# A change to a kernel

A Trainium2 kernel in raw Bass. Each change is traced through the code before it is run; then its result is given, and at the end why.

## The inputs

From the reference program:

~~~python
D_MODEL = 1024
BATCH = 1
SEQ = 512
DEPTH = 2
DEC_BATCH = 8
DEC_SEQ = 1
PAST_LEN = 2048
PAGE_SIZE = 128
N_A_LAYERS = DEPTH // 2
N_B_LAYERS = DEPTH - N_A_LAYERS
H_A = 4
DK_A = D_MODEL // 2 // H_A
DV_A = D_MODEL // H_A
QK_A = H_A * DK_A
VW_A = H_A * DV_A
GATE_RANK = 16
GATE_TAU = 16.0
GLA_CHUNK = 32
IN_A = 2 * QK_A + 2 * VW_A + GATE_RANK
H_B = 8
DH_B = D_MODEL // (2 * H_B)
DV_B = 2 * DH_B
KW_B = H_B * 2 * DH_B
VW_B = H_B * DV_B
Q_BLOCK = 128
N_EXPERTS = 16
N_GROUPS = 4
EXPERTS_PER_GROUP = N_EXPERTS // N_GROUPS
TOP_K = 2
D_FF_EXPERT = D_MODEL // 2
DEEPNORM_ALPHA = (2.0 * DEPTH) ** 0.25
DEEPNORM_BETA = (8.0 * DEPTH) ** -0.25
LN_EPS = 1e-5
RMS_EPS = 1e-6
NEG_BIG = -1e30
kernel_name = 'yoco_gla_diffattn_grouped_moe_step'
~~~

The reference program's inputs, by name, type and shape:

~~~text
x_prompt: float32 [1, 512, 1024]
x_sample: float32 [8, 1, 1024]
c_prompt: float32 [1, 1024]
c_sample: float32 [8, 1024]
state_gla: float32 [1, 8, 4, 128, 256]
cache_k: float32 [160, 128, 8, 128]
cache_v: float32 [160, 128, 8, 128]
page_table: int32 [8, 16]
w_ada: float32 [2, 1024, 6144]
b_ada: float32 [2, 6144]
ln_mix_g: float32 [2, 1024]
ln_mix_b: float32 [2, 1024]
ln_ffn_g: float32 [2, 1024]
ln_ffn_b: float32 [2, 1024]
w_in_a: float32 [1, 1024, 3088]
w_gate_up_a: float32 [1, 16, 512]
b_gate_a: float32 [1, 512]
gn_a: float32 [1, 256]
w_o_a: float32 [1, 1024, 1024]
w_ada_kv: float32 [1024, 2048]
b_ada_kv: float32 [2048]
w_kv: float32 [1024, 2048]
w_q_b: float32 [1, 1024, 1024]
lam_q1: float32 [1, 64]
lam_k1: float32 [1, 64]
lam_q2: float32 [1, 64]
lam_k2: float32 [1, 64]
subln_b: float32 [1, 128]
w_o_b: float32 [1, 1024, 1024]
w_router: float32 [1024, 16]
b_router: float32 [16]
w_exp_gate: float32 [2, 16, 1024, 512]
w_exp_up: float32 [2, 16, 1024, 512]
w_exp_down: float32 [2, 16, 512, 1024]
~~~

## The kernel

This version passes the check below. Parts that the changes do not touch are left out, as marked.

~~~python
import math
from contextlib import ExitStack, nullcontext
import numpy as np
import concourse.bass as bass
from concourse import mybir
F32 = mybir.dt.float32
I32 = mybir.dt.int32
ALU = mybir.AluOpType
ACT = mybir.ActivationFunctionType
AX = mybir.AxisListType
P = 128
D = 1024
KT = D // P
SEQ, NS = 512, 8
TOK = SEQ + NS
TILES = [(i, P) for i in range(SEQ // P)] + [(SEQ // P, NS)]
NTT = len(TILES)
PAST, PAGE = 2048, 128
PAGES = PAST // PAGE
HA, DKA, DVA, CH = 4, 128, 256, 32
HB, DHB, DVB = 8, 64, 128
NE, NG, EPG, FF = 16, 4, 4, 512
DEPTH = 2
ALPHA = (2.0 * DEPTH) ** 0.25
LN_EPS, RMS_EPS, NEG = 1e-5, 1e-6, -1e30
LAM_INIT = 0.8 - 0.6 * math.exp(-0.3 * 1)
# ... lines 27 to 30 left out
MIN_PAIRS = NE // 2
LAST = SLOT_TILES + 1
NVEC = 6 * DEPTH + 2
held = []
def m_semaphore(nc, name):
    s = nc.alloc_semaphore(name=name)
    held.append(s)
    return nullcontext(s)
def free_semaphores(nc):
    nc.all_engine_barrier()
    nc.clear_and_free_semaphores(list(held))
    held.clear()
    nc.all_engine_barrier()
class Mem:
# ... lines 45 to 47 left out
def allocate(nc, ctx):
    m = Mem()
    def sb(name, shape, dt=F32):
# ... lines 51 to 58 stand in the diff
    m.mv = sb("mv", [P, NTT, 2])
    m.st6 = sb("st6", [P, 2, 6])
    m.rs = sb("rs", [P, 2, NTT])
    m.dest = sb("dest", [P, 2, NTT], I32)
    m.wts = sb("wts", [P, 2, NTT])
    m.idx = sb("idx", [P, SLOT_TILES], I32)
# ... lines 65 to 70 stand in the diff
    m.psd = lambda n: m.ps[n]
    m.modD = nc.dram_tensor("mod_rows", (NVEC, NS + 1, D), F32).ap()
# ... lines 73 to 78 left out
def view(t, off, *shape):
    n = int(np.prod(shape))
    v = t[:, off:off + n]
    if len(shape) == 2:
        return v.rearrange("p (a b) -> p a b", b=shape[1])
    if len(shape) == 3:
        return v.rearrange("p (a b c) -> p a b c", b=shape[1], c=shape[2])
    return v
def wait(eng, sem, value):
    if not isinstance(value, int) or value > 0:
        eng.wait_ge(sem, value)
def first_chunks(nc, ctx, m, name, src):
    m.wr = [view(m.W, u * 4096, KT, 512) for u in range(2)]
    return [(m.wr[c], src.rearrange("(p k) n -> p k n", k=KT)[:, :, c * 512:(c + 1) * 512],
             ctx.enter_context(m_semaphore(nc, f"{name}_w_in{c}"))) for c in range(2)]
def stage_constants(nc, ctx, m):
    s_z = ctx.enter_context(m_semaphore(nc, "const_filled"))
    s_id = ctx.enter_context(m_semaphore(nc, "ident_ok"))
    with nc.Block() as block:
        @block.gpsimd
        def _(g):
            nc.gpsimd.memset(m.ident[:, :], 0.0).then_inc(s_z, 1)
            nc.gpsimd.memset(m.ones[:, :], 1.0)
            nc.gpsimd.memset(m.mv[:, :, :], 1.0)
            nc.gpsimd.memset(m.xt[:, :, TOK:SEQ + 32], 0.0)
            g.wait_ge(s_z, 1)
            nc.gpsimd.affine_select(out=m.ident[:, :], in_=m.ident[:, :], compare_op=ALU.not_equal, fill=1.0,
                                    base=0, pattern=[[-1, P]], channel_multiplier=1).then_inc(s_id, 1)
        @block.vector
        def _(v):
            v.wait_ge(s_id, 1)
            nc.vector.tensor_reduce(out=m.fold[:, :], in_=m.ident[:, :].rearrange("p (g r) -> p r g", r=32), axis=AX.X, op=ALU.add)
def sample_parts(nc, m, bank, lhs, w):
    for k in range(KT):
        g = k % 4
        last = nc.tensor.matmul(bank[32 * g:32 * g + 32, :], lhs[:, k, :], w[:, k, :], start=(k < 4), stop=(k >= 4),
                                tile_position=(0, 32 * g))
# ... lines 116 to 164 stand in the diff
            for k in range(KT):
                last = nc.tensor.transpose(m.ps[0][:, k * 16:k * 16 + NS + 1],
                                           crow.rearrange("b (p k) -> b k p", k=KT)[:, k, :],
# ... lines 168 to 244 stand in the diff
        @block.sync
# ... lines 246 to 254 stand in the diff
                sp.dma_start(buf, src).then_inc(loaded, 16)
            if keep_rows:
                for i, r in TILES:
                    sp.wait_ge(xm_ok, i + 1)
# ... lines 259 to 261 left out
            if have < nvec == 3:
                sp.wait_ge(gate_in, 32)
        @block.vector
# ... lines 265 to 271 stand in the diff
                if i >= 2:
                    v.wait_ge(tr, i - 1)
                    if keep_rows:
                        v.wait_ge(rows_out[i % 2], 16 * (i // 2))
                nc.vector.scalar_tensor_tensor(out=xm[i % 2][0:r, :], in0=m.mod[0:r, kind, 1, :], scalar=1.0,
                                               in1=m.x[0:r, i, :], op0=ALU.add, op1=ALU.mult)
                v.drain()
                nc.vector.tensor_tensor(xm[i % 2][0:r, :], xm[i % 2][0:r, :], m.mod[0:r, kind, 0, :], ALU.add).then_inc(xm_ok, 1)
        @block.tensor
        def _(pe):
            for i, r in TILES:
                pe.wait_ge(xm_ok, i + 1)
                if i >= 2:
                    pe.wait_ge(cp, i - 1)
# ... lines 286 to 289 left out
                last.then_inc(tr, 1)
        @block.scalar
        def _(s):
            for i, r in TILES:
                s.wait_ge(tr, i + 1)
                for n in range(2):
                    last = nc.scalar.copy(m.xt[:, 4 * n:4 * n + 4, i * P:i * P + r],
                                          m.ps[4 * (i % 2) + n][:, :].rearrange("p (k t) -> p k t", t=P)[:, :, 0:r])
                last.then_inc(cp, 1)
def stage_gla_project(nc, ctx, m, a, ahead):
    sem = lambda n: ctx.enter_context(m_semaphore(nc, f"glap_{n}"))
    w_in = [loaded for _, _, loaded in ahead]
    g_in, qk_mm, qk_ev, vr_mm, v_ev, r_ev, gd_mm, gd_ev, z_mm, z_ev, ab, ex, ln = (sem(n) for n in
        ("g_in", "qk_mm", "qk_ev", "vr_mm", "v_ev", "r_ev", "gd_mm", "gd_ev", "z_mm", "z_ev", "abs", "exp", "ln"))
    sh_mm, sh_cp, sm_mm, sm_ev = (sem(n) for n in ("sh_mm", "sh_cp", "sm_mm", "sm_ev"))
    shares = m.R[:, 6144:6656]
    m.v = view(m.W, 8192, NTT, D)
    m.r = view(m.W, 13312, NTT, D)
    m.q = view(m.W, 18432, HA, TOK)
    m.k = view(m.W, 18432 + HA * TOK, HA, TOK)
    m.g = m.R[:, 0:HA * TOK]
    m.gp, m.gs = view(m.R, 0, SEQ // P, HA, P), view(m.R, HA * SEQ, HA, NS)
    t1 = m.R[:, HA * TOK:2 * HA * TOK]
    wgd = view(m.R, 2 * HA * TOK, KT, 16)
    wgu = m.R[0:16, 2 * HA * TOK + 128:2 * HA * TOK + 640]
# ... lines 315 to 325 stand in the diff
                        sp.wait_ge(vr_mm, (NTT - 1) * (c - 3))
                    sp.dma_start(m.wr[c % 2], w_src[:, :, c * 512:(c + 1) * 512]).then_inc(w_in[c % 2], 16)
# ... lines 328 to 333 left out
        def _(pe):
            for c in range(2):
                pe.wait_ge(w_in[c], 16)
                for h in range(HA):
# ... lines 338 to 340 left out
                    for k in range(KT):
                        w = m.wr[c][:, k, h * P:(h + 1) * P]
                        nc.tensor.matmul(m.ps[n % 2][:, :], w, m.xt[:, k, 0:SEQ], start=(k == 0), stop=(k == KT - 1))
# ... lines 344 to 349 stand in the diff
                nc.tensor.matmul(m.ps[0][0:16, :], wgd[:, k, :], m.xt[:, k, 0:SEQ], start=(k == 0), stop=(k == KT - 1))
# ... lines 351 to 354 left out
            for h in range(HA):
                if h >= 1:
                    pe.wait_ge(z_ev, h)
# ... lines 358 to 360 left out
            for c in range(4):
                pe.wait_ge(w_in[c % 2], 16 * (c // 2 + 2))
                wait(pe, sh_cp, c)
                sample_parts(nc, m, m.ps[0], m.xt[:, :, SEQ:SEQ + 32], m.wr[c % 2]).then_inc(sh_mm, 1)
# ... lines 365 to 374 stand in the diff
        @block.scalar
        def _(s):
            for n in range(2 * HA):
                s.wait_ge(qk_mm, n + 1)
                dst = (m.q, m.k)[n // HA]
                scale = DKA ** -0.5 if n < HA else 1.0
# ... lines 381 to 386 stand in the diff
            nc.scalar.activation(t1, t1, ACT.Exp, scale=-1.0).then_inc(ex, 1)
            s.wait_ge(ex, 1)
            nc.scalar.activation(t1, t1, ACT.Ln, bias=1.0).then_inc(ln, 1)
            for c in range(4):
                s.wait_ge(sh_mm, c + 1)
                wait(s, sm_mm, c)
                nc.scalar.copy(shares, m.ps[0][:, :]).then_inc(sh_cp, 1)
# ... lines 394 to 397 left out
                        nc.scalar.activation(m.r[:, i, (c - 2) * 512:(c - 1) * 512], m.ps[4 + n % 4][:, :], ACT.Silu).then_inc(r_ev, 1)
# ... lines 399 to 406 stand in the diff
            for h in range(HA):
                v.wait_ge(z_mm, h + 1)
                nc.vector.tensor_scalar(m.gp[:, :, h, :], m.ps[2][:, :].rearrange("p (i t) -> p i t", t=P), bg[:, h:h + 1], None, ALU.add)
                nc.vector.tensor_scalar(m.gs[:, h, :], m.ps[3][:, 0:NS], bg[:, h:h + 1], None, ALU.add).then_inc(z_ev, 1)
            for c in range(2):
                for i in range(NTT - 1):
# ... lines 413 to 418 stand in the diff
                    v.drain()
                    nc.vector.tensor_tensor(m.g, m.g, t1, ALU.subtract)
                    v.drain()
                    nc.vector.tensor_scalar(m.g, m.g, 1.0 / TAU, None, ALU.mult)
def stage_gla_prompt(nc, ctx, m, a):
    sem = lambda n: ctx.enter_context(m_semaphore(nc, f"gla_{n}"))
    fill_ok, tab_ok, zero_ok = sem("fill_ok"), sem("tab_ok"), sem("zero_ok")
    dif_ok, exp_ok, fac_ok, kl_tr, kl_ok, at_mm, at_ok, ds_mm, s_ok, o_mm, o_ev, s_out = (
        sem(n) for n in ("dif_ok", "exp_ok", "fac_ok", "kl_tr", "kl_ok", "at_mm", "at_ok", "ds_mm", "s_ok", "o_mm",
                         "o_ev", "s_out"))
# ... lines 429 to 432 left out
    def take(*shape):
        v = view(m.R, off[0], *shape)
# ... lines 435 to 440 left out
    S = [view(m.W, u * D, HA, DVA) for u in range(2)]
# ... lines 442 to 447 left out
    def odd_even(t):
        pairs = t.rearrange("p h (a b t) -> p h a b t", b=2, t=CH)
        return pairs[:, :, :, 0, :], pairs[:, :, :, 1, :]
    with nc.Block() as block:
        @block.gpsimd
        def _(g):
            nc.gpsimd.memset(reset, 1.0).then_inc(fill_ok, 1)
            nc.gpsimd.memset(tri, 1.0).then_inc(fill_ok, 1)
            g.wait_ge(fill_ok, 2)
            nc.gpsimd.memset(reset[:, :, 0:1], 0.0).then_inc(tab_ok, 1)
            nc.gpsimd.affine_select(out=tri, in_=tri, compare_op=ALU.is_ge, fill=0.0, base=0, pattern=[[1, P]],
                                    channel_multiplier=-1).then_inc(tab_ok, 1)
        @block.vector
        def _(v):
# ... lines 462 to 500 left out
            def state(i):
                v.wait_ge(ds_mm, i + 1)
                for h in range(HA):
                    new, ds = S[(i + 1) % 2][:, h, :], m.ps[4 + h // 2][:, (h % 2) * DVA:(h % 2 + 1) * DVA]
# ... lines 505 to 615 left out
        def _(sp):
            most = 2 * MIN_PAIRS * P
            sp.dma_start(m.yD[most:SLOTS, :].rearrange("(t p) n -> p t n", p=P),
                         m.lnr[:, 0:1, :].to_broadcast([P, (SLOTS - most) // P, D])).then_inc(y_fill, 16)
            sp.wait_ge(y_fill, 16)
            sp.wait_ge(s_ok, NTL)
            sp.dma_start(a["s_prompt"].rearrange("l b h k v -> k (l b h) v"), S[0]).then_inc(s_out, 16)
            sp.wait_ge(s_out, 16)
def stage_gla_sample(nc, ctx, m, a):
    sem = lambda n: ctx.enter_context(m_semaphore(nc, f"glas_{n}"))
# ... lines 626 to 628 left out
    st = view(m.W, 0, NS * HA, DVA)
# ... lines 630 to 633 left out
    src = a["state_gla"].rearrange("l b h k v -> k (l b h) v")
    dst = a["s_sample"].rearrange("l b h k v -> k (l b h) v")
    with nc.Block() as block:
        @block.sync
        def _(sp):
            for n in range(NS // 2):
                c = slice(2 * n * HA, 2 * (n + 1) * HA)
                sp.dma_start(st[:, c, :], src[:, c, :]).then_inc(st_in[n], 16)
            for b in range(NS):
                sp.wait_ge(s_ok, b + 1)
                sp.dma_start(dst[:, b * HA:(b + 1) * HA, :], st[:, b * HA:(b + 1) * HA, :]).then_inc(o_out, 16)
            sp.wait_ge(o_out, 16 * NS)
        @block.gpsimd
        def _(g):
            nc.gpsimd.memset(sel, 0.0).then_inc(sel_ok, 1)
            g.wait_ge(sel_ok, 1)
            nc.gpsimd.affine_select(out=sel.rearrange("r (b n) -> r b n", n=P), in_=sel.rearrange("r (b n) -> r b n", n=P),
                                    compare_op=ALU.not_equal, fill=1.0, base=0, pattern=[[-1, NS], [0, P]],
                                    channel_multiplier=1).then_inc(dg_ok, 1)
        @block.scalar
        def _(s):
            nc.scalar.activation(eg, m.gs, ACT.Exp).then_inc(eg_ok, 1)
# ... lines 656 to 676 left out
        def _(pe):
# ... lines 678 to 687 left out
            for b in range(NS):
# ... lines 689 to 691 left out
                for h in range(HA):
                    last = nc.tensor.matmul(m.ps[4 + h][32 * h:32 * h + NS, 0:DVA], qsel[:, h, b * NS:(b + 1) * NS],
# ... lines 694 to 704 stand in the diff
    shares = [m.R[:, 3 * D + 512 * n:3 * D + 512 * (n + 1)] for n in range(2)]
    ss = m.R[:, 5 * D:5 * D + NTT * groups].rearrange("p (i g) -> p i g", g=groups)
    w = view(m.W, 0, KT, D)
    order = [TILES[-1]] + TILES[:-1]
    ln = LayerNorm(nc, ctx, m, name)
    with nc.Block() as block:
        @block.sync
# ... lines 712 to 717 stand in the diff
        def _(g):
            for i, r in order:
                ln.offset(g, i, r)
        @block.scalar
        def _(s):
            def transposed(s, n):
                i, r = order[n]
                s.wait_ge(tr, n + 1)
                for c in range(2):
                    last = nc.scalar.copy(m.xt[:, 4 * c:4 * c + 4, i * P:i * P + r],
                                          m.ps[2 * (n % 2) + c][:, :].rearrange("p (k t) -> p k t", t=P)[:, :, 0:r])
                last.then_inc(cp, 1)
            s.wait_ge(eps_ok, 1)
            for n, (i, r) in enumerate(order):
                s.wait_ge(sq_ok, n + 1)
                nc.scalar.activation(ss[0:r, i, :], ss[0:r, i, :], ACT.Sqrt, scale=1.0 / width, bias=m.small[0:r, 500:501]).then_inc(sd_ok, 1)
# ... lines 734 to 747 left out
        def _(v):
            nc.vector.memset(m.small[:, 500:501], RMS_EPS)
            nc.vector.memset(m.small[:, 501:502], LN_EPS).then_inc(eps_ok, 1)
# ... lines 751 to 761 left out
            for n, (i, r) in enumerate(order):
# ... lines 763 to 766 left out
                row = m.v[0:r, i, :].rearrange("p (g w) -> p g w", g=groups)
                nc.vector.tensor_tensor(row, row, gn[0:r, :].unsqueeze(1).to_broadcast([r, groups, width]), ALU.mult)
                v.drain()
                last = nc.vector.tensor_tensor(row, row, ss[0:r, i, :].unsqueeze(2).to_broadcast([r, groups, width]), ALU.mult)
                if gate_r:
# ... lines 772 to 777 stand in the diff
                ln.mixed(v, i, r, [m.ps[b] for b in banks]).then_inc(ev, 1)
# ... lines 779 to 783 left out
        def _(pe):
            def transpose(n):
                i, r = order[n]
                pe.wait_ge(row_ok, n + 1)
                wait(pe, cp, n - 1)
# ... lines 789 to 792 left out
                last.then_inc(tr, 1)
            def project(n):
                i, r = order[n]
                pe.wait_ge(cp, n + 1)
                wait(pe, ev, n - 1)
# ... lines 798 to 818 left out
class LayerNorm:
    def __init__(self, nc, ctx, m, name):
        sem = lambda n: ctx.enter_context(m_semaphore(nc, f"{name}_ln_{n}"))
        self.nc, self.m = nc, m
        self.var_ok, self.sd_ok, self.bias_ok, self.scaled = (sem(n) for n in ("var_ok", "sd_ok", "bias_ok", "scaled"))
        self.gained, self.done = sem("gained"), sem("done")
        self.tiles = self.sds = self.scales = self.offsets = 0
# ... lines 826 to 858 left out
    def scalar(self, s, i, r):
# ... lines 860 to 864 left out
        nc.scalar.activation(m.x[0:r, i, :], m.x[0:r, i, :], ACT.Identity, scale=m.rs[0:r, 0, i:i + 1],
                             bias=m.rs[0:r, 1, i:i + 1]).then_inc(self.scaled, 1)
# ... lines 867 to 870 left out
def load_expert(sp, m, weights, tile, u, free=None):
    e = tile if isinstance(tile, int) else sp.value_load(m.texp[0:1, tile], min_val=0, max_val=NE - 1)
    for name, buf, source, loaded, k in weights:
# ... lines 874 to 877 left out
def stage_route(nc, ctx, m, l, a, weights):
    sem = lambda n: ctx.enter_context(m_semaphore(nc, f"route{l}_{n}"))
    w_in, ln_in, tab, mm, ev, sel_ok, rk_mm, hot_ok, idx_mm, tri_ok = (sem(n) for n in
        ("w_in", "ln_in", "tab", "mm", "ev", "sel_ok", "rk_mm", "hot_ok", "idx_mm", "tri_ok"))
# ... lines 882 to 888 left out
    shares = take(1, SEQ + 32)[:, 0, :]
    before = take(NTT + 1, NE)
# ... lines 891 to 904 left out
    NJ = 2 * NTT
    tok, tile0, row0 = take(1, NTT)[:, 0, :], take(1, SLOT_TILES + 1)[:, 0, :], take(1, P)[:, 0, :]
    slot, row = take(2, NTT), take(1, NJ)[:, 0, :]
# ... lines 908 to 911 left out
        def _(sp):
            sp.dma_start(wr[:, :, 0:NE], a["w_router"].rearrange("(p k) n -> p k n", k=KT)).then_inc(w_in, 16)
            sp.dma_start(br, a["b_router"].partition_broadcast(P)).then_inc(w_in, 16)
            sp.dma_start(m.lnr[:, 0, :], a["ln_ffn_g"][l].partition_broadcast(P)).then_inc(ln_in, 16)
            sp.dma_start(m.lnr[:, 1, :], a["ln_ffn_b"][l].partition_broadcast(P)).then_inc(ln_in, 16)
            load_expert(sp, m, weights, 0, 0)
            load_expert(sp, m, weights[0:2], 1, 1)
            sp.wait_ge(ln_in, 32)
# ... lines 920 to 965 left out
        def _(s):
            s.wait_ge(sh_mm, 1)
            nc.scalar.copy(shares[:, 0:SEQ], m.ps[0][:, :]).then_inc(sh_cp, 1)
            s.wait_ge(ev, 1)
            nc.scalar.activation(E, L, ACT.Exp).then_inc(ex_ok, 1)
# ... lines 971 to 1097 left out
def stage_experts(nc, ctx, m, l, weights):
    sem = lambda n: ctx.enter_context(m_semaphore(nc, f"moe{l}_{n}"))
    x_in, y_out = ([sem(f"{n}{u}") for u in range(2)] for n in ("x_in", "y_out"))
    x_tr, x_cp, gu_mm, zeroed, e_ok, h_ok, h_tr, h_cp, d_mm, y_v, y_s = (sem(n) for n in
        ("x_tr", "x_cp", "gu_mm", "zeroed", "e_ok", "h_ok", "h_tr", "h_cp", "d_mm", "y_v", "y_s"))
    NT = SLOT_TILES
# ... lines 1104 to 1116 left out
        pairs = eng.value_load(m.texp[0:1, NT:NT + 1], min_val=0, max_val=NT // 2 - MIN_PAIRS) + MIN_PAIRS
# ... lines 1118 to 1125 left out
    with nc.Block() as block:
# ... lines 1127 to 1149 left out
        def _(pe):
# ... lines 1151 to 1173 left out
            def down(u, n, wd_value, full):
# ... lines 1175 to 1178 left out
                def product(a):
                    for k in range(FT):
                        for c in range(2):
                            at = 64 * (a if c == 0 else 1 - a)
                            last = nc.tensor.matmul(psy[c][at:at + 64, :], ht[u][:, k, 64 * (1 - a):64 * (2 - a)],
                                                    wd[u][:, k, c * 512:(c + 1) * 512],
                                                    start=(k == 0), stop=(k == FT - 1), tile_position=(0, at))
                    return last
                both_halves(d_mm, full, product)
            def step(i, u, t):
# ... lines 1189 to 1195 left out
                def product(a):
                    for k in range(KT):
                        for ps, w, at in ((psg, wg, 64 * a), (psu, wu, 64 * (1 - a))):
                            last = nc.tensor.matmul(ps[at:at + 64, :], xgt[u][:, k, 64 * a:64 * (a + 1)], w[u][:, k, :],
                                                    start=(k == 0), stop=(k == KT - 1), tile_position=(0, at))
                    return last
# ... lines 1202 to 1211 left out
            pairs = tiles(pe, step)
# ... lines 1213 to 1216 left out
        def _(s):
# ... lines 1218 to 1235 left out
            def step(i, u, t):
# ... lines 1237 to 1249 left out
            pairs = tiles(s, step)
# ... lines 1251 to 1253 left out
        def _(v):
# ... lines 1255 to 1257 left out
            last.then_inc(zeroed, 1)
# ... lines 1259 to 1262 left out
            def step(i, u, t):
                n = 2 * i + u
                v.wait_ge(e_ok, n + 1)
                if t is None or t >= 2:
                    v.wait_ge(h_tr, n - 1)
                V.tensor_tensor(hs[u], es[u], psu[:, :], ALU.mult).then_inc(h_ok, 1)
                if t != 0:
# ... lines 1270 to 1283 stand in the diff
                if i >= 2:
                    g.wait_ge(f_ok, i - 1)
                for c in range(2):
                    g.indirect_dma_start(out=y[i % 2][c][0:r, :], out_offset=None, in_=m.yD,
                                         in_offset=bass.IndirectOffsetOnAxis(ap=m.dest[0:r, c, i:i + 1], axis=0)
# ... lines 1289 to 1294 left out
        def _(v):
            nc.vector.memset(m.small[:, 501:502], LN_EPS).then_inc(w_ok, 1)
# ... lines 1297 to 1308 left out
        def _(s):
# ... lines 1310 to 1314 left out
            weigh(*TILES[0])
            for i, r in TILES:
# ... lines 1317 to 1324 stand in the diff
            if stores is not None:
                for i, r in TILES:
                    sp.wait_ge(ln.done, i + 1)
                    dst = (stores[0].rearrange("b t n -> (b t) n")[i * P:(i + 1) * P, :] if i < NTT - 1
# ... lines 1329 to 1342 stand in the diff
    mm, ev, out, mod_in = sem("mm"), sem("ev"), sem("stored"), sem("next_mod_in")
    sh_mm, sh_cp, sm_mm, sm_ev = (sem(n) for n in ("sh_mm", "sh_cp", "sm_mm", "sm_ev"))
    shares = m.R[:, 6144:6656]
    m.kk = view(m.W, 13312, NTT, D)
    m.vv = view(m.W, 18432, NTT, D)
    w_src = a["w_kv"].rearrange("(p k) n -> p k n", k=KT)
    with nc.Block() as block:
        @block.sync
        def _(sp):
            modulation_rows(sp, m, next_vec, 0, 3, mod_in)
            for c in range(2, 4):
                sp.wait_ge(mm, (NTT - 1) * (c - 1))
                sp.dma_start(m.wr[c % 2], w_src[:, :, c * 512:(c + 1) * 512]).then_inc(w_in[c % 2], 16)
            for j, (t, name) in enumerate(((m.kk, "k"), (m.vv, "v"))):
                sp.wait_ge(ev, 2 * (NTT - 1) * (j + 1))
# ... lines 1358 to 1362 left out
            sp.wait_ge(mod_in, 32)
# ... lines 1364 to 1380 left out
        def _(s):
            for c in range(4):
                s.wait_ge(sh_mm, c + 1)
                wait(s, sm_mm, c)
                nc.scalar.copy(shares, m.ps[0][:, :]).then_inc(sh_cp, 1)
                s.wait_ge(sm_mm, c + 1)
                nc.scalar.copy((m.kk, m.vv)[c // 2][0:NS, NTT - 1, (c % 2) * 512:(c % 2 + 1) * 512],
                               m.ps[1][0:NS, :]).then_inc(sm_ev, 1)
        @block.vector
        def _(v):
            for c in range(4):
                for i in range(NTT - 1):
                    n = c * (NTT - 1) + i
                    v.wait_ge(mm, n + 1)
                    nc.vector.tensor_copy((m.kk, m.vv)[c // 2][:, i, (c % 2) * 512:(c % 2 + 1) * 512],
                                          m.ps[4 + n % 4][:, :]).then_inc(ev, 1)
def stage_queries(nc, ctx, m, a, ahead):
    sem = lambda n: ctx.enter_context(m_semaphore(nc, f"q_{n}"))
    w_in = [loaded for _, _, loaded in ahead]
    mm, ev, smm, sev, qs_out, l_in, l_sum, l_exp, l_row, l_mm, tab0, tab1, tab2, tab3 = (sem(n) for n in
# ... lines 1401 to 1415 left out
    shares = m.R[:, 7168:7680]
# ... lines 1417 to 1425 left out
        def _(sp):
            for n, name in enumerate(("lam_q1", "lam_q2", "lam_k1", "lam_k2")):
                sp.dma_start(lrow[:, n * DHB:(n + 1) * DHB], a[name]).then_inc(l_in, 16)
            sp.dma_start(m.pt, a["page_table"].rearrange("b j -> (b j)").unsqueeze(0)).then_inc(pt_in, 16)
            sp.wait_ge(pt_in, 16)
            sp.wait_ge(sev, 2)
            sp.dma_start(m.qsD, qs).then_inc(qs_out, 16)
            sp.wait_ge(qs_out, 16)
# ... lines 1434 to 1519 left out
def stage_attention(nc, ctx, m, a):
    sem = lambda n: ctx.enter_context(m_semaphore(nc, f"at_{n}"))
# ... lines 1522 to 1541 left out
    ct = [m.R[:, base + 4128 + 512 * u:base + 4128 + 512 * (u + 1)] for u in range(2)]
# ... lines 1543 to 1557 left out
    S, BT, lw = view(m.W, o1, NP, C), m.bt, m.lw
# ... lines 1559 to 1574 left out
    with nc.Block() as block:
# ... lines 1576 to 1626 left out
            def body(b):
                g.wait_ge(q_in, 16 * b + 16)
                for n, j in enumerate(g_pages):
                    g.wait_ge(k_in[j % RING], 16 * (PAGES // RING) * b + 16 * (j // RING + 1))
                    wait(g, ks_ok, NP * b + (g_pages[n - 2] + 1 - (NP if n < 2 else 0)))
                    G.tensor_tensor(g_prod[n % 2], kp[j % RING], qb, ALU.mult).then_inc(pp_ok, 1)
# ... lines 1633 to 1778 left out
        def _(v):
# ... lines 1780 to 1794 left out
            def unit(b, i):
                st = isinstance(b, int)
# ... lines 1797 to 1830 left out
            def body(b):
                st = isinstance(b, int)
# ... lines 1833 to 1860 left out
                V.tensor_tensor(S, S, MISC[:, P:P + C].unsqueeze(1).to_broadcast([P, NP, C]), ALU.subtract).then_inc(sh_ok, 1)
# ... lines 1862 to 1866 left out
                V.tensor_copy(lw[:, :, 0:C], lsum.unsqueeze(1).to_broadcast([P, GRP, C])).then_inc(l_ok, 1)
# ... lines 1868 to 1877 left out
OUTS = [("y_prompt", (1, SEQ, D)), ("y_sample", (NS, 1, D)), ("s_prompt", (1, 1, HA, DKA, DVA)),
        ("s_sample", (1, NS, HA, DKA, DVA)), ("k_prompt", (1, SEQ // PAGE, PAGE, HB, 2 * DHB)),
        ("v_prompt", (1, SEQ // PAGE, PAGE, HB, DVB)), ("k_sample", (NS, 1, HB, 2 * DHB)),
        ("v_sample", (NS, 1, HB, DVB))]
def build(nc, a):
    held.clear()
# ... lines 1884 to 1902 stand in the diff
        stage_shared_kv(nc, ctx, m, a, w_first, 6)
        w_first = first_chunks(nc, ctx, m, "q", a["w_q_b"][0])
        stage_modulate(nc, ctx, m, "mix1", 6, 3, have=3, ahead=w_first)
# ... lines 1906 to 1918 stand in the diff
    from concourse import mybir as _mybir
# ... lines 1920 to 1931 left out
~~~

## The check

Each version is built for the chip and then run in the instruction-level simulator with its race detector on. The run must end, and the outputs must be finite and agree with the reference within bounds. A version can fail by a data race, a semaphore race, a deadlock, NaN or inf, wrong values, a read of memory that it has not written, or a refusal by the build. The simulator fills memory that was never written with NaN and refuses most reads of bytes that still belong to an earlier tile.

## Change 1, to the kernel above

~~~diff
--- before.py
+++ after.py
@@ -51,8 +51,9 @@
         return ctx.enter_context(nc.sbuf_tensor(name, shape, dt))
     m.x = sb("x_res", [P, NTT, D])
     m.xt = sb("xt", [P, KT, SEQ + 32])
-    m.mod = sb("mod", [P, 2, 3, D])
-    m.lnr = sb("lnr", [P, 2, D])
+    m.M = sb("arena_m", [P, 8 * D])
+    m.mod = m.M[:, 0:6 * D].rearrange("p (s v n) -> p s v n", v=3, n=D)
+    m.lnr = view(m.M, 6 * D, 2, D)
     m.ident = sb("ident", [P, P])
     m.ones = sb("ones", [P, P])
     m.fold = sb("fold", [P, 32])
@@ -65,6 +66,7 @@
     m.texp = sb("texp", [1, SLOT_TILES + 1], I32)
     m.full = sb("full", [1, SLOT_TILES], I32)
     m.small = sb("small", [P, 512])
+    m.ct = view(m.small, 224, KT, 32)
     m.W = sb("arena_w", [P, 24576])
     m.R = sb("arena_r", [P, 9984])
     m.ps = [ctx.enter_context(nc.psum_tensor(f"ps{i}", [P, 512], F32)) for i in range(8)]
@@ -116,49 +118,79 @@
     return last
 def sample_sum(nc, m, bank, shares):
     return nc.tensor.matmul(bank[0:32, :], m.fold[:, :], shares, start=True, stop=True)
-def stage_ada(nc, ctx, m, a):
+class Ada:
+    COLS = 4 * 512
+    STEPS = KT // 2
+    def __init__(self, nc, ctx, m, a, name, groups, bufs, bias, rows, banks):
+        sem = lambda n: ctx.enter_context(m_semaphore(nc, f"{name}_ada_{n}"))
+        self.nc, self.m, self.groups = nc, m, groups
+        self.bufs = [view(b, 0, 2, self.COLS) for b in bufs]
+        self.bias, self.rows, self.banks = bias, rows, banks
+        self.w_in = [sem(f"w_in{u}") for u in range(len(bufs))]
+        self.b_in, self.used, self.mm, self.ev = (sem(n) for n in ("b_in", "used", "mm", "ev"))
+        self.stored = [sem(f"stored{u}") for u in range(len(rows))]
+        self.src = []
+        for v in groups:
+            l, w, b = ((v // 6, a["w_ada"], a["b_ada"]) if v < 6 * DEPTH else (None, a["w_ada_kv"], a["b_ada_kv"]))
+            c0 = (v - 6 * (DEPTH if l is None else l)) * D
+            w, b = (w, b) if l is None else (w[l], b[l])
+            self.src.append((w.rearrange("(p k) n -> p k n", k=KT)[:, :, c0:c0 + self.COLS], b[c0:c0 + self.COLS]))
+    def load(self, sp, s):
+        n, q, u = s // self.STEPS, s % self.STEPS, s % len(self.bufs)
+        if q == 0:
+            wait(sp, self.mm, n)
+            sp.dma_start(self.bias, self.src[n][1].unsqueeze(0)).then_inc(self.b_in, 16)
+        wait(sp, self.used, s - len(self.bufs) + 1)
+        sp.dma_start(self.bufs[u], self.src[n][0][:, 2 * q:2 * q + 2, :]).then_inc(self.w_in[u], 16)
+    def product(self, pe, s):
+        n, q, u = s // self.STEPS, s % self.STEPS, s % len(self.bufs)
+        bank = self.banks[n % len(self.banks)]
+        pe.wait_ge(self.w_in[u], 16 * (s // len(self.bufs) + 1))
+        if q == 0:
+            wait(pe, self.ev, n - len(self.banks) + 1)
+            pe.wait_ge(self.b_in, 16 * n + 16)
+            for g in range(4):
+                self.nc.tensor.matmul(bank[32 * g:32 * g + 32, :], self.m.ones[0:1, 0:32], self.bias[:, 512 * g:512 * g + 512],
+                                      start=True, stop=False, tile_position=(0, 32 * g))
+        for k in range(2):
+            for g in range(4):
+                last = self.nc.tensor.matmul(bank[32 * g:32 * g + 32, :], self.m.ct[:, 2 * q + k, :],
+                                             self.bufs[u][:, k, 512 * g:512 * g + 512], start=False,
+                                             stop=(q == self.STEPS - 1 and k == 1), tile_position=(0, 32 * g))
+        last.then_inc(self.used, 1)
+        if q == self.STEPS - 1:
+            pe.wait_ge(self.used, s + 1)
+            pe.nop().then_inc(self.mm, 1)
+    def evacuate(self, eng, copy, n):
+        u = n % len(self.rows)
+        eng.wait_ge(self.mm, n + 1)
+        wait(eng, self.stored[u], 64 * (n // len(self.rows)))
+        copy(self.rows[u], self.banks[n % len(self.banks)][:, :]).then_inc(self.ev, 1)
+    def store(self, eng, n):
+        eng.wait_ge(self.ev, n + 1)
+        for g in range(4):
+            eng.dma_start(self.m.modD[self.groups[n] + g // 2, :, (g % 2) * 512:(g % 2 + 1) * 512],
+                          self.rows[n % len(self.rows)][32 * g:32 * g + NS + 1, :]).then_inc(self.stored[n % len(self.rows)], 16)
+    def finish(self, eng):
+        for u in range(len(self.rows)):
+            wait(eng, self.stored[u], 64 * ((len(self.groups) + len(self.rows) - 1 - u) // len(self.rows)))
+def stage_ada(nc, ctx, m, a, load_x, ahead):
     sem = lambda n: ctx.enter_context(m_semaphore(nc, n))
-    c_in, ct_ps, ct_ok = sem("ada_c_in"), sem("ada_ct_ps"), sem("ada_ct_ok")
-    w_in = [sem(f"ada_w_in{u}") for u in range(2)]
-    b_in = [sem(f"ada_b_in{u}") for u in range(2)]
-    mm, ev, copied, summed = (sem(f"ada_{n}") for n in ("mm", "ev", "copied", "summed"))
-    st = [sem(f"ada_stored{u}") for u in range(2)]
+    c_in, ct_ps, ct_ok, zeroed = sem("c_in"), sem("ct_ps"), sem("ct_ok"), sem("ct_zeroed")
     crow = m.R[0:NS + 1, 0:D]
-    ct = view(m.R, D, KT, 32)
-    shares = m.R[:, 6 * D:7 * D]
-    w = [view(m.W, u * KT * D, KT, D) for u in range(2)]
-    brow = [m.R[0:NS + 1, (2 + u) * D:(3 + u) * D] for u in range(2)]
-    out = [m.R[0:NS + 1, (4 + u) * D:(5 + u) * D] for u in range(2)]
-    pw = [a["w_ada"][l].rearrange("(p k) (v n) -> v p k n", k=KT, n=D) for l in range(DEPTH)]
-    pw.append(a["w_ada_kv"].rearrange("(p k) (v n) -> v p k n", k=KT, n=D))
-    pb = [a["b_ada"][l].rearrange("(v n) -> v n", n=D) for l in range(DEPTH)]
-    pb.append(a["b_ada_kv"].rearrange("(v n) -> v n", n=D))
-    parts = [(0, 0, 3), (1, 6, 3), (2, 12, 1)]
+    ada = Ada(nc, ctx, m, a, "mix0", [0], [m.W[:, (2 + u) * 4096:(3 + u) * 4096] for u in range(4)], m.R[0:1, D:3 * D],
+              [m.R[:, 3 * D:3 * D + 512]], [m.ps[1]])
     with nc.Block() as block:
         @block.sync
         def _(sp):
             sp.dma_start(crow[0:NS, :], a["c_sample"]).then_inc(c_in, 16)
             sp.dma_start(m.R[NS:NS + 1, 0:D], a["c_prompt"]).then_inc(c_in, 16)
-            def load(src, i, u, n2):
-                sp.dma_start(w[u], pw[src][bass.ds(2 * i + u, 1)].rearrange("a p k n -> p (a k) n")).then_inc(w_in[u], 16)
-                sp.dma_start(brow[u], pb[src][bass.ds(2 * i + u, 1)].to_broadcast([NS + 1, D])).then_inc(b_in[u], 16)
-            for src, v0, pairs in parts:
-                if src == 0:
-                    for u in range(2):
-                        load(src, 0, u, 0)
-                lo = 1 if src == 0 else 0
-                def body(i):
-                    for u in range(2):
-                        sp.wait_ge(mm, 2 * i + (v0 + u - 1))
-                        sp.wait_ge(ev, 2 * i + (v0 + u - 1))
-                        load(src, i, u, 0)
-                if pairs - lo > 1:
-                    with sp.Fori(lo, pairs) as i:
-                        body(i)
-                else:
-                    body(lo)
-            for u in range(2):
-                sp.wait_ge(st[u], 16 * NVEC // 2)
+            for q in range(Ada.STEPS):
+                ada.load(sp, q)
+            sp.dma_start(m.x[:, 0:NTT - 1, :], load_x[0].rearrange("b (i p) n -> p (b i) n", p=P)).then_inc(load_x[2], 16)
+            sp.dma_start(m.x[0:NS, NTT - 1, :], load_x[1].rearrange("b s n -> (b s) n")).then_inc(load_x[2], 16)
+            for buf, src, loaded in ahead:
+                sp.dma_start(buf, src).then_inc(loaded, 16)
         @block.tensor
         def _(pe):
             pe.wait_ge(c_in, 32)
@@ -168,77 +200,25 @@
                                            m.ident[0:NS + 1, 0:NS + 1])
             last.then_inc(ct_ps, 1)
             pe.wait_ge(ct_ok, 1)
-            def body(i, v0):
-                for u in range(2):
-                    pe.wait_ge(w_in[u], 16 * i + 8 * v0 + 16)
-                    for n in range(2):
-                        last = sample_parts(nc, m, m.ps[n], ct, w[u][:, :, n * 512:(n + 1) * 512])
-                    last.then_inc(mm, 1)
-                    pe.wait_ge(copied, 2 * i + (v0 + u + 1))
-                    if not (v0 == 0 and u == 0 and isinstance(i, int) and i == 0):
-                        pe.wait_ge(ev, 2 * i + (v0 + u))
-                    for n in range(2):
-                        last = sample_sum(nc, m, m.ps[2 + n], shares[:, n * 512:(n + 1) * 512])
-                    last.then_inc(summed, 1)
-            for src, v0, pairs in parts:
-                if src == 0:
-                    body(0, 0)
-                    with pe.Fori(1, pairs) as i:
-                        body(i, v0)
-                elif pairs > 1:
-                    with pe.Fori(0, pairs) as i:
-                        body(i, v0)
-                else:
-                    body(0, v0)
+            for q in range(Ada.STEPS):
+                ada.product(pe, q)
         @block.vector
         def _(v):
-            nc.vector.memset(ct, 0.0)
-            v.drain()
+            nc.vector.memset(m.ct, 0.0).then_inc(zeroed, 1)
+            v.wait_ge(zeroed, 1)
             v.wait_ge(ct_ps, 1)
-            nc.vector.tensor_copy(ct[:, :, 0:NS + 1], m.ps[0][:, 0:16 * KT].rearrange("p (k c) -> p k c", c=16)[:, :, 0:NS + 1]).then_inc(ct_ok, 1)
-            def body(i, v0):
-                for u in range(2):
-                    v.wait_ge(summed, 2 * i + (v0 + u + 1))
-                    v.wait_ge(b_in[u], 16 * i + 8 * v0 + 16)
-                    if not (v0 == 0 and isinstance(i, int) and i == 0):
-                        v.wait_ge(st[u], 16 * i + 8 * v0)
-                    for n in range(2):
-                        c = slice(n * 512, (n + 1) * 512)
-                        last = nc.vector.tensor_tensor(out[u][:, c], m.ps[2 + n][0:NS + 1, :], brow[u][:, c], ALU.add)
-                    last.then_inc(ev, 1)
-            body(0, 0)
-            with v.Fori(1, 3) as i:
-                body(i, 0)
-            with v.Fori(0, 3) as i:
-                body(i, 6)
-            body(0, 12)
+            nc.vector.tensor_copy(m.ct[:, :, 0:NS + 1], m.ps[0][:, 0:16 * KT].rearrange("p (k c) -> p k c", c=16)[:, :, 0:NS + 1]).then_inc(ct_ok, 1)
         @block.scalar
         def _(s):
-            def copy(v):
-                s.wait_ge(mm, v + 1)
-                if not isinstance(v, int):
-                    s.wait_ge(summed, v)
-                for n in range(2):
-                    last = nc.scalar.copy(shares[:, n * 512:(n + 1) * 512], m.ps[n][:, :])
-                last.then_inc(copied, 1)
-            def store(v, u):
-                s.wait_ge(ev, v + 1)
-                s.dma_start(m.modD[bass.ds(v, 1)].rearrange("a b n -> (a b) n"), out[u]).then_inc(st[u], 16)
-            copy(0)
-            with s.Fori(0, NVEC // 2 - 1) as i:
-                for u in range(2):
-                    copy(2 * i + u + 1)
-                    store(2 * i + u, u)
-            s.wait_ge(summed, NVEC - 1)
-            copy(NVEC - 1)
-            for v in (NVEC - 2, NVEC - 1):
-                store(v, v % 2)
+            ada.evacuate(s, nc.scalar.copy, 0)
+            ada.store(s, 0)
+            ada.finish(s)
 def modulation_rows(sp, m, vec, v0, v1, done):
     sp.dma_start(m.mod[0:NS, 1, v0:v1, :], m.modD[vec + v0:vec + v1, 0:NS, :].rearrange("v b n -> b v n")).then_inc(done, 16)
     sp.dma_start(m.mod[:, 0, v0:v1, :], m.modD[vec + v0:vec + v1, NS, :].partition_broadcast(P)).then_inc(done, 16)
-def stage_modulate(nc, ctx, m, name, vec, nvec, have=0, load_x=None, keep_rows=False, ahead=()):
+def stage_modulate(nc, ctx, m, name, vec, nvec, have=0, x_in=None, keep_rows=False, ahead=()):
     sem = lambda n: ctx.enter_context(m_semaphore(nc, f"{name}_{n}"))
-    mod_in, gate_in, x_in, xm_ok, tr, cp = (sem(n) for n in ("mod_in", "gate_in", "x_in", "xm_ok", "transposed", "copied"))
+    mod_in, gate_in, xm_ok, tr, cp = (sem(n) for n in ("mod_in", "gate_in", "xm_ok", "transposed", "copied"))
     rows_out = [sem(f"rows_out{u}") for u in range(2)]
     xm = [m.R[:, u * D:(u + 1) * D] for u in range(2)]
     with nc.Block() as block:
@@ -246,9 +226,6 @@
         def _(sp):
             if not have:
                 modulation_rows(sp, m, vec, 0, 2, mod_in)
-            if load_x is not None:
-                sp.dma_start(m.x[:, 0:NTT - 1, :], load_x[0].rearrange("b (i p) n -> p (b i) n", p=P)).then_inc(x_in, 16)
-                sp.dma_start(m.x[0:NS, NTT - 1, :], load_x[1].rearrange("b s n -> (b s) n")).then_inc(x_in, 16)
             if have < nvec == 3:
                 modulation_rows(sp, m, vec, 2, 3, gate_in)
             for buf, src, loaded in ahead:
@@ -265,7 +242,7 @@
         def _(v):
             if not have:
                 v.wait_ge(mod_in, 32)
-            if load_x is not None:
+            if x_in is not None:
                 v.wait_ge(x_in, 32)
             for i, r in TILES:
                 kind = i // (NTT - 1)
@@ -315,11 +292,16 @@
     gd = m.R[0:16, 2 * HA * TOK + 640:2 * HA * TOK + 640 + TOK]
     bg = m.small[:, 0:HA]
     w_src = a["w_in_a"][0].rearrange("(p k) n -> p k n", k=KT)
+    ada = Ada(nc, ctx, m, a, "glap", [2, 4, 12, 6], [m.M[:, u * 4096:(u + 1) * 4096] for u in range(2)], m.R[0:1, 7680:7680 + Ada.COLS],
+              [m.R[:, 6656 + 512 * u:7168 + 512 * u] for u in range(2)], [m.ps[6], m.ps[7], m.ps[2], m.ps[3]])
     with nc.Block() as block:
         @block.sync
         def _(sp):
-            for c in range(6):
+            ada_next = {2: range(0, 5), 3: range(5, 9), 4: range(9, 13), 5: range(13, 16)}
+            for c in range(1, 6):
                 if c >= 2:
+                    for step in ada_next[c]:
+                        ada.load(sp, step)
                     if c - 2 < 2:
                         sp.wait_ge(qk_mm, HA * (c - 1))
                     else:
@@ -344,6 +326,7 @@
                         last = nc.tensor.matmul(m.ps[2 + n % 2][:, 0:NS], w, m.xt[:, k, SEQ:TOK],
                                                 start=(k == 0), stop=(k == KT - 1))
                     last.then_inc(qk_mm, 1)
+                    ada.product(pe, n)
             pe.wait_ge(g_in, 48)
             pe.wait_ge(qk_ev, 2 * HA)
             for k in range(KT):
@@ -365,10 +348,14 @@
                 for i in range(NTT - 1):
                     n = c * (NTT - 1) + i
                     wait(pe, *((v_ev, n - 3) if n - 4 < 2 * (NTT - 1) else (r_ev, n - 3 - 2 * (NTT - 1))))
+                    if n == 2:
+                        pe.wait_ge(ada.ev, 2)
                     for k in range(KT):
                         last = nc.tensor.matmul(m.ps[4 + n % 4][:, :], m.xt[:, k, i * P:(i + 1) * P],
                                                 m.wr[c % 2][:, k, :], start=(k == 0), stop=(k == KT - 1))
                     last.then_inc(vr_mm, 1)
+                    if c < 2:
+                        ada.product(pe, 2 * HA + n)
                 pe.wait_ge(sh_cp, c + 1)
                 wait(pe, sm_ev, c)
                 sample_sum(nc, m, m.ps[1], shares).then_inc(sm_mm, 1)
@@ -381,6 +368,9 @@
                 nc.scalar.activation(dst[:, n % HA, 0:SEQ], m.ps[n % 2][:, :], ACT.Copy, scale=scale)
                 nc.scalar.activation(dst[:, n % HA, SEQ:TOK], m.ps[2 + n % 2][:, 0:NS], ACT.Copy,
                                      scale=scale).then_inc(qk_ev, 1)
+                if n == HA:
+                    ada.store(s, 0)
+            ada.store(s, 1)
             s.wait_ge(z_ev, HA)
             nc.scalar.activation(t1, m.g, ACT.Abs).then_inc(ab, 1)
             s.wait_ge(ab, 1)
@@ -399,8 +389,13 @@
                 s.wait_ge(sm_mm, c + 1)
                 nc.scalar.activation((m.v, m.r)[c // 2][0:NS, NTT - 1, (c % 2) * 512:(c % 2 + 1) * 512], m.ps[1][0:NS, :],
                                      (ACT.Copy, ACT.Silu)[c // 2]).then_inc(sm_ev, 1)
+                if 1 <= c <= 2:
+                    ada.store(s, 1 + c)
+            ada.finish(s)
         @block.vector
         def _(v):
+            for n in range(2):
+                ada.evacuate(v, nc.vector.tensor_copy, n)
             v.wait_ge(gd_mm, 1)
             nc.vector.tensor_copy(gd[:, 0:SEQ], m.ps[0][0:16, :])
             nc.vector.tensor_copy(gd[:, SEQ:TOK], m.ps[1][0:16, 0:NS]).then_inc(gd_ev, 1)
@@ -413,6 +408,7 @@
                     n = c * (NTT - 1) + i
                     v.wait_ge(vr_mm, n + 1)
                     nc.vector.tensor_copy(m.v[:, i, c * 512:(c + 1) * 512], m.ps[4 + n % 4][:, :]).then_inc(v_ev, 1)
+                ada.evacuate(v, nc.vector.tensor_copy, 2 + c)
                 if c == 1:
                     v.wait_ge(ln, 1)
                     nc.vector.tensor_scalar(m.g, m.g, 0.0, None, ALU.min)
@@ -694,11 +690,11 @@
                                             st[:, b * HA + h, :], start=(b == 0), stop=(b == NS - 1),
                                             tile_position=(0, 32 * h))
             last.then_inc(o_mm, 1)
-def stage_mix_output(nc, ctx, m, name, groups, gain, gate_r, factor, w_o, next_vec):
+def stage_mix_output(nc, ctx, m, name, groups, gain, gate_r, factor, w_o, ln_rows, gate_vec, next_vec):
     sem = lambda n: ctx.enter_context(m_semaphore(nc, f"{name}_{n}"))
     gn_in, w_in, eps_ok, sq_ok, sd_ok, row_ok, tr, cp, mm, ev, sh_mm, sh_cp = (sem(n) for n in
         ("gn_in", "w_in", "eps_ok", "sq_ok", "sd_ok", "row_ok", "tr", "cp", "mm", "ev", "sh_mm", "sh_cp"))
-    mod_in = sem("next_mod_in")
+    mod_in, ln_in, gate_in = sem("next_mod_in"), sem("ln_in"), sem("gate_in")
     width = D // groups
     gn = m.R[:, 0:width]
     sq = [m.R[:, (1 + u) * D:(2 + u) * D] for u in range(2)]
@@ -712,6 +708,10 @@
         def _(sp):
             sp.dma_start(gn, gain.partition_broadcast(P)).then_inc(gn_in, 16)
             sp.dma_start(w, w_o.rearrange("(p k) n -> p k n", k=KT)).then_inc(w_in, 16)
+            if gate_vec is not None:
+                modulation_rows(sp, m, gate_vec - 2, 2, 3, gate_in)
+            for n, row in enumerate(ln_rows):
+                sp.dma_start(m.lnr[:, n, :], row.partition_broadcast(P)).then_inc(ln_in, 16)
             modulation_rows(sp, m, next_vec, 0, 2, mod_in)
             sp.wait_ge(mod_in, 32)
         @block.gpsimd
@@ -772,6 +772,9 @@
                     v.drain()
                     last = nc.vector.tensor_tensor(m.v[0:r, i, :], m.v[0:r, i, :], m.r[0:r, i, :], ALU.mult)
                 last.then_inc(row_ok, 1)
+            v.wait_ge(ln_in, 32)
+            if gate_vec is not None:
+                v.wait_ge(gate_in, 32)
             for n, (i, r) in enumerate(order):
                 v.wait_ge(mm, n + 1)
                 banks = (6, 7) if n == 0 else (4, 5) if n % 2 else (6, 7)
@@ -1270,14 +1273,21 @@
                     y_copy(1 - u, n - 1, 16 * (i + u - 1))
             pairs = tiles(v, step)
             y_copy(1, 2 * pairs - 1, 16 * (pairs - 1))
-def stage_combine(nc, ctx, m, l, stores=None, next_vec=None):
+def stage_combine(nc, ctx, m, l, a, stores=None, next_vec=None, ada_groups=()):
     sem = lambda n: ctx.enter_context(m_semaphore(nc, f"comb{l}_{n}"))
     y_in = [sem(f"y_in{u}") for u in range(2)]
     mod_in = sem("next_mod_in")
     w_ok, y1_ok, f_ok, out = sem("w_ok"), sem("y1_ok"), sem("f_ok"), sem("stored")
     y = [[m.R[:, (2 * u + c) * D:(2 * u + c + 1) * D] for c in range(2)] for u in range(2)]
     ln = LayerNorm(nc, ctx, m, f"comb{l}")
+    ada = ada_groups and Ada(nc, ctx, m, a, f"comb{l}", ada_groups, [m.W[:, u * 4096:(u + 1) * 4096] for u in range(4)],
+                             m.R[0:1, 7 * D:9 * D], [m.R[:, 4 * D + 512 * u:4 * D + 512 * (u + 1)] for u in range(2)],
+                             [m.ps[0], m.ps[1]])
     with nc.Block() as block:
+        @block.tensor
+        def _(pe):
+            for step in range(len(ada_groups) * Ada.STEPS):
+                ada.product(pe, step)
         @block.gpsimd
         def _(g):
             for i, r in TILES:
@@ -1317,8 +1327,15 @@
                 if i + 1 < NTT:
                     weigh(*TILES[i + 1])
                 ln.scalar(s, i, r)
+            for n in range(len(ada_groups)):
+                ada.evacuate(s, nc.scalar.copy, n)
+                ada.store(s, n)
+            if ada_groups:
+                ada.finish(s)
         @block.sync
         def _(sp):
+            for step in range(len(ada_groups) * Ada.STEPS):
+                ada.load(sp, step)
             if next_vec is not None:
                 modulation_rows(sp, m, next_vec, 0, 2, mod_in)
                 sp.wait_ge(mod_in, 32)
@@ -1329,14 +1346,6 @@
                            else stores[1].rearrange("b s n -> (b s) n"))
                     sp.dma_start(dst, m.x[0:r, i, :]).then_inc(out, 16)
                 sp.wait_ge(out, 16 * NTT)
-def stage_ln_rows(nc, ctx, m, name, g, b):
-    s_in = ctx.enter_context(m_semaphore(nc, f"{name}_in"))
-    with nc.Block() as block:
-        @block.sync
-        def _(sp):
-            sp.dma_start(m.lnr[:, 0, :], g.partition_broadcast(P)).then_inc(s_in, 16)
-            sp.dma_start(m.lnr[:, 1, :], b.partition_broadcast(P)).then_inc(s_in, 16)
-            sp.wait_ge(s_in, 32)
 def stage_shared_kv(nc, ctx, m, a, ahead, next_vec):
     sem = lambda n: ctx.enter_context(m_semaphore(nc, f"kv_{n}"))
     w_in = [loaded for _, _, loaded in ahead]
@@ -1884,19 +1893,21 @@
     with ExitStack() as ctx:
         m = allocate(nc, ctx)
         stage_constants(nc, ctx, m)
-        stage_ada(nc, ctx, m, a)
         w_first = first_chunks(nc, ctx, m, "glap", a["w_in_a"][0])
-        stage_modulate(nc, ctx, m, "mix0", 0, 3, load_x=(a["x_prompt"], a["x_sample"]), ahead=w_first)
-        stage_ln_rows(nc, ctx, m, "lnm0", a["ln_mix_g"][0], a["ln_mix_b"][0])
+        x_in = ctx.enter_context(m_semaphore(nc, "x_in"))
+        stage_ada(nc, ctx, m, a, (a["x_prompt"], a["x_sample"], x_in), w_first)
+        stage_modulate(nc, ctx, m, "mix0", 0, 2, x_in=x_in)
         stage_gla_project(nc, ctx, m, a, w_first)
         stage_gla_prompt(nc, ctx, m, a)
         stage_gla_sample(nc, ctx, m, a)
-        stage_mix_output(nc, ctx, m, "glao", HA, a["gn_a"][0], True, 1.0, a["w_o_a"][0], 3)
+        stage_mix_output(nc, ctx, m, "glao", HA, a["gn_a"][0], True, 1.0, a["w_o_a"][0],
+                         (a["ln_mix_g"][0], a["ln_mix_b"][0]), 2, 3)
+        free_semaphores(nc)
         stage_modulate(nc, ctx, m, "ffn0", 3, 3, have=2, keep_rows=True)
         weights = expert_weights(nc, ctx, m, 0, a)
         stage_route(nc, ctx, m, 0, a, weights)
         stage_experts(nc, ctx, m, 0, weights)
-        stage_combine(nc, ctx, m, 0, next_vec=12)
+        stage_combine(nc, ctx, m, 0, a, next_vec=12, ada_groups=(8, 10))
         free_semaphores(nc)
         w_first = first_chunks(nc, ctx, m, "kv", a["w_kv"])
         stage_modulate(nc, ctx, m, "kvm", 12, 2, have=2, ahead=w_first)
@@ -1906,13 +1917,13 @@
         stage_queries(nc, ctx, m, a, w_first)
         stage_attention(nc, ctx, m, a)
         free_semaphores(nc)
-        stage_ln_rows(nc, ctx, m, "lnm1", a["ln_mix_g"][1], a["ln_mix_b"][1])
-        stage_mix_output(nc, ctx, m, "diffo", HB, a["subln_b"][0], False, 1.0 - LAM_INIT, a["w_o_b"][0], 9)
+        stage_mix_output(nc, ctx, m, "diffo", HB, a["subln_b"][0], False, 1.0 - LAM_INIT, a["w_o_b"][0],
+                         (a["ln_mix_g"][1], a["ln_mix_b"][1]), None, 9)
         stage_modulate(nc, ctx, m, "ffn1", 9, 3, have=2, keep_rows=True)
         weights = expert_weights(nc, ctx, m, 1, a)
         stage_route(nc, ctx, m, 1, a, weights)
         stage_experts(nc, ctx, m, 1, weights)
-        stage_combine(nc, ctx, m, 1, stores=(a["y_prompt"], a["y_sample"]))
+        stage_combine(nc, ctx, m, 1, a, stores=(a["y_prompt"], a["y_sample"]))
 def kernel(**inputs):
     import numpy as _np
     import concourse.bacc as _bacc
~~~

### Trace

1. Inventory, in diff order.
- `allocate`: `m.mod` and `m.lnr` become views of `m.M` (8192 columns, the same bytes in total). `m.ct` becomes `m.small` columns 224 to 479.
- `stage_ada` becomes class `Ada`, 2048 columns per group, four steps of two k. The first stage does group 0 only, in `ps[1]`, and also loads `x` and the first weights.
- `stage_modulate`: the x load is replaced by a wait on `x_in`.
- `stage_gla_project`: groups 2, 4, 12, 6 on `ps[6], ps[7], ps[2], ps[3]`, weights in `m.M`, rows and bias in `m.R`. Chunks 1 to 5 remain on SP.
- `stage_mix_output`: loads of the LN rows and the gate row. `stage_combine`: groups 8 and 10 in `ps[0]`, `ps[1]`.
- `stage_ln_rows` removed; `build` adds one `free_semaphores`.

2. Do the groups fill every `modD` row before it is read? Group v fills rows v and v+1. Group 0 gives 0 and 1 for mix0; 2, 4, 12, 6 give 2 to 7 and 12, 13; 8 and 10 give 8 to 11. Reads follow: gate row 2, then 3 and 4, 5, 12 and 13, then 6 to 8 in the kv stage, 9 and 10, 11. Row 8 comes from combine 0, whose `ada.finish(s)` precedes the kv stage. For v = 12, `l` is None and `c0` is 0. All rows are covered.

3. `stage_ada` by hand. Buffers are `m.W` columns 8192 to 24575 and the first chunks take 0 to 8191, so they are disjoint. In `m.R`, crow takes 0 to 1023, bias 1024 to 3071, rows 3072 to 3583. Loads s = 0 to 3 have `used` targets of at most 0. Product 0 waits `w_in` 16 and `b_in` 16. The bias matmuls start one quadrant each, so the four `start=True` clear separate zero regions, and `start=False` follows. All 128 partitions are written before the copy.

4. Is the `pe.nop().then_inc(self.mm, 1)` an early signal? The Trainium skill says an increment on a trailing nop is no completion signal. Here `pe.wait_ge(self.used, s + 1)` stands before it, and `used` is attached to the last matmul, while matmuls complete in program order. The nop is safe.

5. `x_in`: two DMAs give 32, and the vector engine waits for 32 in mix0. The LN rows' removed wait is replaced by `v.wait_ge(ln_in, 32)` ahead of `ln.mixed`; the gate row gets `gate_in` 32. The y fill in `stage_gla_prompt` now reads `m.lnr` bytes that hold Ada weights: written and finite, though how the fill rows are used is not printed.

6. Space in `stage_gla_project`: g and t1 end at 4160, wgd at 4288, wgu at 4800, gd at 5320; shares 6144 to 6655, rows 6656 to 7679, bias 7680 to 9727 of 9984. They are disjoint. `m.M` was last read in mix0, a finished block.

7. Can SP and PE block each other there? SP loads 0 to 4; load(4) needs `mm` 1 and `used` 3, which PE reaches after step 3 at n = 3. Chunk 2 then needs `qk_mm` 4. Loads 5 to 8: load(8) needs `mm` 2 and `used` 7, reached at n = 7. Loads 9 to 12 need at most `used` 11 and `mm` 3, reached by vr n = 3, which uses chunk 2, already issued. Loads 13 to 15 need at most `used` 14, reached at vr n = 5 on chunk 3. `finish` wants 64*(5//2) = 128 and 64*(4//2) = 128, and each slot gets two stores of 64. There is no cycle.

8. Banks 6 and 7: groups 0 and 1 (steps 0 to 7) run in the qk loop, which uses banks 0 to 3. The vr loop reaches bank 6 at n = 2, where `pe.wait_ge(ada.ev, 2)` covers both banks.

9. Banks 2 and 3: group index 2 begins at `ada.product(pe, 2 * HA + n)` with vr n = 0, that is step 8, into `ps[2]`. Who touched `ps[2]` last? The vector engine, in the z loop: `nc.vector.tensor_scalar(m.gp[:, :, h, :], m.ps[2][:, :]...`, then `m.ps[3][:, 0:NS]` with `z_ev`. For h = 3 this read is confirmed by `z_ev` 4, not by `z_ev` 3.

10. Does PE know `z_ev` 4 before step 8? In the z loop it waits `pe.wait_ge(z_ev, h)`, so 3 at most. Next are `w_in[0]` 32, `wait(pe, sh_cp, 0)` (skipped), the sample parts into `ps[0]`, the vr matmul for n = 0 with a `v_ev` target of -3 (skipped), then `product(8)`. Its waits are `w_in[0]` 16*5 = 80, `b_in` 48, and `ev` with target 2-4+1 = -1 (skipped).

11. Could the DMA waits carry the order through SP? Load 8 waits `mm` 2 and `used` 7, both PE increments. Chunk 2 waits `qk_mm` 4. Neither passes through the vector engine's z reads. `ada.ev` 2 at n = 2 comes from evacuations placed before the z loop in vector order. The first wait that implies `z_ev` 4 is `pe.wait_ge(sh_cp, c + 1)`, since the scalar engine has passed `s.wait_ge(z_ev, HA)`; it stands after steps 8 to 11.

12. So the bias matmul of step 8 writes all four quadrants of `ps[2]` while the h = 3 read may still be running. The Trainium skill treats a TensorE write with a VectorE read in one bank and quadrant as a collision. Lines 358 to 360 after the z wait are left out. The earlier version did not touch banks 2 and 3 again in this block, so it needed no `z_ev` 4 there, but those lines are unseen. Bank 3 (step 12) is ordered by `sh_cp` 1.

13. Remaining places. Combine 0: y takes `m.R` 0 to 4095, rows 4096 to 5119, bias 7168 to 9215; the buffers lie in `m.W`; `evacuate` follows `mm`. Whether hidden stages write `m.small` 224 to 479 before combine 0 is not printed. In combine 1 `ada_groups` is empty and every loop is void. The new `free_semaphores` comes after the waits on the new DMAs.

14. Weighing: the only fault on printed lines is the unordered pair on `ps[2]`, the step 8 matmuls against the vector read for h = 3. DMA latency may keep them apart in time, but no semaphore orders them, and a race detector is expected to object. The forecast is a data race, with the unseen lines as the main doubt.

Verdict before the run: it fails with a data race (chance of passing: 27 in 100).

### Result

The version failed with a data race.

~~~text
PsumBankConflict: PSUM bank conflict (core 0): PE WRITE(ps2) and the earlier DVE READ(ps2) both use PSUM bank 2, partitions 0-31, and nothing orders them: the earlier instruction is DVE instruction #24 and engine PE is only synchronized with DVE instructions through #23.
Prior Instruction I-976 : DVE TensorScalarPtr wait:S[glap_z_mm]>=4 out=[dt.float32@arena_r_set+384:[[9984, 128], [512, 4], [1, 128]]] in=[dt.float32@ps2_set:[[512, 128], [1, 512]], dt.float32@small_set+3:[[512, 128], [1, 1]]] op0=AluOpType.add reverse0=False op1=AluOpType.bypass reverse1=False apply_transpose=False is_tensor_scalar_addr=False is_scalar_tensor_tensor=False is_tensor_tensor_scan=False negate_second_output=False 
Current Instruction I-610 :  PE Matmult wait:S[glap_ada_b_in]>=48 out=[dt.float32@ps2_set:[[512, 32], [1, 512]]] in=[dt.float32@arena_r_set+7680:[[9984, 1], [1, 512]], dt.float32@ones_set:[[128, 1], [1, 32]]] start_tensor_calc=True stop_tensor_calc=False tile_size=(32, 32) tile_position=(0, 0) 
~~~

## Trying a fix

Steps 9 to 12 found this fault: PE instruction I-610 is the step 8 bias matmul (`glap_ada_b_in` 48), and DVE #24 is I-976, the h = 3 read of `ps2`. PE is synchronized only through #23, so it needs `z_ev` at `HA` first.

~~~diff
--- before.py
+++ after.py
@@ -356,4 +356,6 @@
                     last.then_inc(vr_mm, 1)
                     if c < 2:
+                        if n == 0:
+                            pe.wait_ge(z_ev, HA)
                         ada.product(pe, 2 * HA + n)
                 pe.wait_ge(sh_cp, c + 1)
~~~

The increment that brings `z_ev` to 4 sits on the h = 3 read of `ps[3]`, which follows the `ps[2]` read in vector order, so the wait covers both banks. All four z matmuls precede it on PE and the vector engine's z loop needs nothing later, so no cycle arises. The remaining doubt is left-out code: a later use of `m.small` columns 224 to 479 or of the arenas could show a second fault. A pass is likely. Chance of passing: 83 in 100.

The patched version passed the check.

The pass confirms that the new wait orders the `ps[2]` pair and that the check reports nothing further. The patched version was not run on a chip. The patch cures the fault and keeps the whole change; it gives up the overlap of step 8 with the vector engine's h = 3 reads. `All four z matmuls` rests on lines 358 to 360, left out; per h the printed reads take two banks, `ps[2]` and `ps[3]`.

## Why change 1 failed

The deciding rule, that PE and vector accesses to one bank and quadrant must be ordered, is in the Trainium skill's PSUM page. Before the change no printed line wrote `ps[2]` again after the z loop in this block, so `z_ev` up to 3 was enough there. On a chip the overlap would raise `PSUM_COLLISION` and spoil data; that they overlap in time is not run.

The trace in hindsight. The cause is the one the trace reached. Steps 9 to 11 decided it and hold. The message settles the doubt left in step 12 about the omitted lines after the z wait: they gave no order.

Step 1's "Chunks 1 to 5 remain on SP" was false: the printed `sp.dma_start(m.wr[c % 2], ...)` stands under `if c >= 2:`, so it loads chunks 2 to 5, and chunks 0 and 1 come from the `ahead` loads in `stage_ada`. The fault does not turn on this. Step 5's remark on the y fill and step 13's on `m.small` rested on lines left out; the patched version keeps both arrangements and passes the check.

To carry over. When a change lends a PSUM bank to a new matmul group inside an existing block, find every other engine that accesses the bank there and check that PE is ordered after its last access in the same quadrants, by a wait of its own or through another engine, as `sh_cp` does for `ps[3]`. A wait for an increment before that access is not enough.
